# A change to a kernel

A Trainium2 kernel in raw Bass. Each change is traced through the code before it is run; then its result is given, and at the end why.

## The inputs

From the reference program:

~~~python
D_MODEL = 1024
BATCH = 1
SEQ = 256
DEPTH = 2
BRANCH_WIDTH = 512
N_BRANCHES = 3
HEAD_DIM = 64
NSA_HEADS = BRANCH_WIDTH // HEAD_DIM
NSA_KV_GROUPS = 2
NSA_GROUP = NSA_HEADS // NSA_KV_GROUPS
NSA_WIDTH = NSA_HEADS * HEAD_DIM
CMP_LEN = 32
CMP_STRIDE = 16
SLC_BLOCK = 64
SLC_TOPN = 16
WINDOW = 512
CMP_HIDDEN = 256
Q_BLOCK = 128
CONV_WIDTH = BRANCH_WIDTH
CONV_K = 3
RET_HEADS = 4
RET_HEAD_DIM = BRANCH_WIDTH // RET_HEADS
RET_WIDTH = RET_HEADS * RET_HEAD_DIM
RET_CHUNK = 128
ROPE_BASE = 10000.0
D_FF = 3584
N_EXPERTS = 8
TOP_K = 2
N_DENSE = (DEPTH + 1) // 2
N_MOE = DEPTH // 2
LN_EPS = 1e-5
ALPHA = (2.0 * DEPTH) ** 0.25
BETA = (8.0 * DEPTH) ** -0.25
SPLIT_SIZES = (NSA_WIDTH, 6 * NSA_KV_GROUPS * HEAD_DIM, 3 * NSA_HEADS,
               CONV_WIDTH, CONV_WIDTH, CONV_WIDTH,
               RET_WIDTH, RET_WIDTH, RET_WIDTH, RET_WIDTH,
               N_BRANCHES * D_MODEL)
IN_COLS = sum(SPLIT_SIZES)
_drawn_inputs = setup_inputs
def setup_inputs(seed: int = 0) -> dict:
    key = jax.random.key(seed)
    ks = jax.random.split(key, 24)
    f32 = jnp.float32
    def nrm(k, shape, scale):
        return jax.random.normal(k, shape, f32) * scale
    L = DEPTH
    return {
        "x": nrm(ks[0], (BATCH, SEQ, D_MODEL), 1.0),
        "w_in": nrm(ks[1], (L, D_MODEL, IN_COLS), D_MODEL ** -0.5),
        "cmp_pos": nrm(ks[2], (L, 2, CMP_LEN, HEAD_DIM), 0.1),
        "cmp_w1": nrm(ks[3], (L, 2, CMP_LEN * HEAD_DIM, CMP_HIDDEN), (CMP_LEN * HEAD_DIM) ** -0.5),
        "cmp_b1": nrm(ks[4], (L, 2, CMP_HIDDEN), 0.01),
        "cmp_w2": nrm(ks[5], (L, 2, CMP_HIDDEN, HEAD_DIM), CMP_HIDDEN ** -0.5),
        "cmp_b2": nrm(ks[6], (L, 2, HEAD_DIM), 0.01),
        "conv_w": nrm(ks[7], (L, CONV_K, CONV_WIDTH), CONV_K ** -0.5),
        "ret_gn_g": 1.0 + nrm(ks[8], (L, RET_WIDTH), 0.01),
        "ret_gn_b": nrm(ks[9], (L, RET_WIDTH), 0.01),
        "w_br": nrm(ks[10], (L, N_BRANCHES, BRANCH_WIDTH, D_MODEL), BETA * BRANCH_WIDTH ** -0.5),
        "w_out": nrm(ks[11], (L, D_MODEL, D_MODEL), BETA * D_MODEL ** -0.5),
        "ln1_g": 1.0 + nrm(ks[12], (L, D_MODEL), 0.01),
        "ln1_b": nrm(ks[13], (L, D_MODEL), 0.01),
        "ln2_g": 1.0 + nrm(ks[14], (L, D_MODEL), 0.01),
        "ln2_b": nrm(ks[15], (L, D_MODEL), 0.01),
        "ffn_gate": nrm(ks[16], (N_DENSE, D_MODEL, D_FF), D_MODEL ** -0.5),
        "ffn_up": nrm(ks[17], (N_DENSE, D_MODEL, D_FF), D_MODEL ** -0.5),
        "ffn_down": nrm(ks[18], (N_DENSE, D_FF, D_MODEL), BETA * D_FF ** -0.5),
        "moe_router": nrm(ks[19], (N_MOE, D_MODEL, N_EXPERTS), D_MODEL ** -0.5),
        "moe_gate": nrm(ks[20], (N_MOE, N_EXPERTS, D_MODEL, D_FF), D_MODEL ** -0.5),
        "moe_up": nrm(ks[21], (N_MOE, N_EXPERTS, D_MODEL, D_FF), D_MODEL ** -0.5),
        "moe_down": nrm(ks[22], (N_MOE, N_EXPERTS, D_FF, D_MODEL), BETA * D_FF ** -0.5),
    }
def setup_inputs(seed=0):
    import zlib
    import numpy as np
    out = dict(_drawn_inputs(seed))
    spreads = {}
    factors = {'cmp_pos': 8.0,
     'cmp_b1': 41.564,
     'cmp_b2': 37.054,
     'ret_gn_g': 34.754,
     'ret_gn_b': 33.178,
     'ln1_g': 2.925,
     'ln2_g': 3.163,
     'ln2_b': 2.989,
     'ln1_b': 4.248}
    for name, (base, spread) in spreads.items():
        noise = np.random.default_rng([zlib.crc32(name.encode()), seed]).standard_normal(out[name].shape)
        drawn = base * np.exp(spread * noise) if base else spread * noise
        out[name] = __import__('jax').numpy.asarray(drawn.astype(out[name].dtype))
    for name, factor in factors.items():
        out[name] = (out[name] * factor).astype(out[name].dtype)
    return out
~~~

## The kernel

This version passes the check below. Parts that the changes do not touch are left out, as marked.

~~~python
from contextlib import ExitStack
import numpy as np
import concourse.bass as bass
from concourse import mybir
F32 = mybir.dt.float32
F32R = mybir.dt.float32r
BF16 = mybir.dt.bfloat16
I32 = mybir.dt.int32
U32 = mybir.dt.uint32
ALU = mybir.AluOpType
ACT = mybir.ActivationFunctionType
AX_X = mybir.AxisListType.X
P = 128
D = 1024
T = 256
TT = T // P
L = 2
DK = D // P
WB = 512
DH = 64
NH = WB // DH
NG = 2
NR = NH // NG
CL, CS = 32, 16
NC = T // CS - 1
CH = 256
RH = 4
RD = WB // RH
FF = 3584
NB = FF // 512
NE = 8
# ... lines 32 to 37 left out
SUB = 2048
MIX = 46
FFN = 6 * NB
LAYER = MIX + FFN
MOE0 = LAYER + MIX
RING = 3
RAW = 6
NEXT = (0, MIX, LAYER, MOE0)
NSUBS = MOE0 + NE * FFN
PA = (0, 1)
SB = 2
# ... lines 49 to 58 stand in the diff
STEPS = []
for _qt in range(TT):
# ... lines 61 to 66 stand in the diff
BRANCH0 = 24
OUT0 = 42
# ... lines 69 to 75 stand in the diff
S_W = S_B2V + DH
def unit_count(u, who):
    return sum(w == who for w in UNITS[:u + 1])
# ... lines 79 to 91 left out
def trunk(nc, wstream, x, consts, constb, small, ln, router, out):
    with ExitStack() as ctx:
# ... lines 94 to 102 left out
        act_hi = sb("act_hi", [P, DK, T], F32R)
        act_lo = sb("act_lo", [P, DK, T], F32R)
        X = sb("X", [P, TT, D])
        merged = sb("merged", [P, DK, T])
        qT = sb("qT", [P, NH // 2, T])
        kT = sb("kT", [P, 2, NG, T])
        vT = sb("vT", [P, 2, T])
        V = sb("V", [P, 2, TT, P])
        tmp = sb("tmp", [P, 2, T])
        hid = tmp[:, :, :].rearrange("p a t -> p (a t)")
        hidT = sb("hidT", [P, 4, NG * NC])
        hbias = sb("hbias", [P, 4])
# ... lines 115 to 126 left out
        gate = sb("gate", [P, TT, 3 * NH])
        kcT = sb("kcT", [P, NG, NC])
        Vc = sb("Vc", [NC, NG, DH])
        cst = sb("cst", [P, C_W])
        cstf = rg[:, :, :].rearrange("p a t -> p (a t)")[:, 0:B_W]
        cb = sb("cb", [P, B_W], BF16)
        sm = sb("sm", [P, L, S_W])
# ... lines 134 to 144 left out
        PS = ctx.enter_context(nc.psum_tensor("PS", [P, 8, 512], F32))
        ident = cst[:, C_ID:C_ID + P]
# ... lines 147 to 152 left out
        valid = cst[:, C_VALID:C_VALID + TT * NC].rearrange("p (t n) -> p t n", t=TT)
        identb = cb[:, B_ID:B_ID + P]
        maskb = cb[:, B_MASK:B_MASK + 2 * P]
# ... lines 156 to 164 stand in the diff
        silu, hidden = bufA, bufB[:, :, 2:T + 2]
# ... lines 166 to 182 left out
        hi_done, lo_done = sem("hi_done"), sem("lo_done")
        sub_used = sem("sub_used")
        half_unit = sem("half_unit")
        act_free, dve_free = sem("act_free"), sem("dve_free")
# ... lines 187 to 189 left out
        z_hi_rdy, vt_ps, v_rdy = sem("z_hi_rdy"), sem("vt_ps"), sem("v_rdy")
        hid_rdy, ht_ps, hbias_rdy, hidT_rdy, w2_ps, kc_rdy = (
            sem(n) for n in ("hid_rdy", "ht_ps", "hbias_rdy", "hidT_rdy", "w2_ps", "kc_rdy"))
# ... lines 193 to 203 left out
        silu_rdy, hid_ff, hT_hi_rdy, hT_rdy = (sem(n) for n in ("silu_rdy", "hid_ff", "hT_hi_rdy", "hT_rdy"))
# ... lines 205 to 209 left out
        esilu_rdy, ehid_rdy, et_ps, ehT_hi, ehT_rdy, y_hi_rdy, y_rdy, scat_ps, acc_rdy = (
            sem(n) for n in ("esilu_rdy", "ehid_rdy", "et_ps", "ehT_hi", "ehT_rdy", "y_hi_rdy", "y_rdy", "scat_ps", "acc_rdy"))
# ... lines 212 to 246 left out
        def _(pe):
# ... lines 248 to 250 left out
            def fm_unit(bank, slot, chunks, rhs_hi, rhs_lo, nk, cols, middle=None):
                for n, c in enumerate(chunks):
# ... lines 253 to 255 left out
                    for k in range(nk):
                        at = slice(k * cols + c * P, k * cols + (c + 1) * P)
                        wh, wl = w_hi[:, slot, at], w_lo[:, slot, at]
# ... lines 259 to 262 left out
            def tm_block(outs, slot, lhs, ks, cols, first, final, at=0):
                for bank, tok, c0 in outs:
                    o = PS[:, bank, :]
                    for n, k in enumerate(ks):
                        lh, ll = lhs(k, tok)
                        w0 = (at + n) * cols + c0
                        wh, wl = w_hi[:, slot, w0:w0 + 512], w_lo[:, slot, w0:w0 + 512]
                        mm(o, lh, wh, start=(first and n == 0), stop=False)
# ... lines 271 to 281 stand in the diff
                            last.then_inc(sub_used, 1)
                    if t == 0:
                        last.then_inc(tok_ps, 1)
# ... lines 285 to 302 left out
            def mixer(l):
                base = LAYER * l
                def unit_free(u):
                    if u >= 2:
                        w = UNITS[u - 2]
                        pe.wait_ge(act_free if w == "act" else dve_free,
                                   unit_count(NU - 1, w) * l + unit_count(u - 2, w))
                def proj(s, u):
                    sub_ready(base + s)
                    unit_free(u)
# ... lines 313 to 340 stand in the diff
                                                   ident[0:24, 0:24])
                    last.then_inc(vt_ps, 1)
# ... lines 343 to 350 stand in the diff
                    pe.wait_ge(const_rdy, 2)
# ... lines 352 to 366 left out
                def scores(j):
                    kind, qt, g, a = STEPS[j]
                    n = NS * l + j
                    if j:
                        pe.wait_ge(exp_rdy, n)
                    if kind == "cmp":
                        m = cmpb[:, qt, :].unsqueeze(1).broadcast_to([P, NH // 2, NC])
                        o = [PS[:, SB + par, 0:8 * NH].rearrange("p (i n) -> p i n", n=16)[:, :, 0:NC]
                             for par in range(2)]
                        for par in range(2):
                            mm(o[par], identb, m, start=True, stop=False, skip_group_check=True)
# ... lines 378 to 475 left out
                def project_out(s):
                    def lhs(k, t):
# ... lines 478 to 485 left out
                    elif s == OUT0 + 2:
# ... lines 487 to 492 stand in the diff
                        elif j:
# ... lines 494 to 505 stand in the diff
                        ret_values((s - 23) // 2)
                    if s == RET0:
# ... lines 508 to 514 left out
                    if s == RET0 + 2:
                        ret_sums(2)
# ... lines 517 to 525 stand in the diff
                    elif s < OUT0:
                        b, n = divmod(s - BRANCH0, 6)
# ... lines 528 to 533 left out
            def dense():
                f0 = MIX
                def up(b, s, which, first=False):
                    banks = (0, 1) if which == "gate" else (6, 7)
                    for n in range(2):
                        sub_ready(s + n)
                        if not first:
                            pe.wait_ge(silu_rdy if which == "gate" else hid_ff, b * 2 + (n - 1))
                        fm_unit(banks[n], (static[0] + n) % RING, (0, 1), xT_hi, xT_lo, DK,
                                2 * P).then_inc(sub_used, 1)
                    static[0] += 2
                def down(b, s, first=False, final=False):
                    def lhs(k, t):
# ... lines 547 to 554 stand in the diff
                        pe.wait_ge(hT_rdy, 2 * b + n + 1)
                        tm_block(outs, (static[0] + n) % RING, lhs, (2 * n, 2 * n + 1), 1024, first and n == 0,
                                 False).then_inc(sub_used, 1)
                    static[0] += 2
# ... lines 559 to 595 left out
            def gather(i, ks=range(DK)):
                if ks[0] == 0:
                    pe.wait_ge(pick_rdy, i + 1)
                for k in ks:
                    for t in range(TT):
                        last = mm(PS[:, TB + k // 4, (k % 4) * P:(k % 4 + 1) * P], X[:, t, k * P:(k + 1) * P],
                                  pick[:, t, :], start=(t == 0), stop=(t == TT - 1))
                    if k % 4 == 3:
                        last.then_inc(gather_ps, 1)
            def experts():
# ... lines 606 to 612 left out
                def up_half(s, at, bank, n):
                    sub_ready(s)
                    tm_block([(bank, 0, 0)], at % RING, lhs_x, range(4 * n, 4 * n + 4), 512, n == 0,
                             n == 1).then_inc(sub_used, 1)
                def hidden_transposes(n):
                    pe.wait_ge(ehid_rdy, n + 1)
# ... lines 619 to 627 stand in the diff
                        sub_ready(s + h)
                        tm_block([(SB + c, 0, 512 * c) for c in range(2)], (at + h) % RING, lhs_h,
                                 (2 * h, 2 * h + 1), 1024, first and h == 0, final and h == 1).then_inc(sub_used, 1)
                def slots_to_tokens(i):
                    pe.wait_ge(back_rdy, i + 1)
                    pe.wait_ge(acc_rdy, i * 4 + 3)
                    for t in range(TT):
# ... lines 635 to 649 stand in the diff
                        c, t = divmod(n, 2)
# ... lines 651 to 654 left out
                        mm(o, to, y_lo[:, of], start=False, stop=True).then_inc(scat_ps, 1)
                with pe.Fori(0, n_items) as i:
                    s0 = i * FFN + MOE0
                    pe.wait_ge(xe_rdy, i * 2 + 2)
# ... lines 659 to 672 stand in the diff
            to_features(0)
# ... lines 674 to 682 left out
        def _(act):
            activate = nc.scalar.activation
            chain = Chain(act, act_chain)
            def split(at, k=0):
                act.wait_ge(landed[at % RAW], (k + (at // RAW + 1)) * 16)
                if at >= RING:
                    act.wait_ge(sub_used, k * 6 + (at - RING + 1))
                activate(w_hi[:, at % RING], raw[:, at % RAW], ACT.Copy).then_inc(hi_done, 1)
            def norm(n):
# ... lines 692 to 699 left out
                if n < 4:
                    for b in range(4):
                        act.wait_ge(norm_ps, 4 * n + b + 1)
                        t, c = divmod(b, 2)
                        activate(xT_hi[:, 4 * c:4 * c + 4, t * P:(t + 1) * P],
                                 PS[:, NORM_BANKS[b], :].rearrange("p (k t) -> p k t", k=4),
                                 ACT.Copy).then_inc(xT_hi_rdy, 1)
            def load_norm(n):
                act.dma_start(lnp[:, :, :], ln[n - 1].partition_broadcast(P)).then_inc(lnp_in, 16)
            def mixer(l):
                base = LAYER * l
                def pa(u):
# ... lines 712 to 732 stand in the diff
                                         ACT.Copy)
# ... lines 734 to 741 stand in the diff
                    elif s == 15:
                        act.wait_ge(dve_free, unit_count(NU - 1, "dve") * l + unit_count(U_CONV_B + 1, "dve"))
                        activate(act_hi[:, 0:4], bufC[:, :, :], ACT.Copy).then_inc(yB_hi, 1)
# ... lines 745 to 769 left out
                def exps(j):
# ... lines 771 to 778 left out
                    for r in range(NR):
                        last = activate(prob[:, r, 0:w], PS[:, SB + r // 2, (r % 2) * T:(r % 2) * T + w], ACT.Exp,
                                        bias=stat[:, 8 + r:9 + r], scale=DH ** -0.5, accum_out=stat[:, 16 + r:17 + r])
                    last.then_inc(exp_rdy, 1)
                def drain_transposes(j):
# ... lines 784 to 787 left out
                    else:
                        activate(probT[:, 0:512], PS[:, TB, :], ACT.Copy).then_inc(ptA_rdy, 1)
                def drain_group(j):
                    kind, qt, g, a = STEPS[j]
                    act.wait_ge(av_ps, 8 * l + sum(s[0] == "full" for s in STEPS[:j + 1]))
                    activate(act_hi[:, 4 + 2 * g:6 + 2 * g, qt * P:(qt + 1) * P],
                             PS[:, YB, 0:2 * P].rearrange("p (c t) -> p c t", c=2), ACT.Copy).then_inc(yA_hi, 1)
# ... lines 795 to 803 stand in the diff
                    after(s)
                    if s < MIX - 2:
# ... lines 806 to 818 stand in the diff
                            if j - 1 in GROUP_ENDS:
                                drain_group(j - 1)
                            if j < NS:
# ... lines 822 to 827 stand in the diff
                        activate(rv[:, t, :], PS[:, MB, :], ACT.Copy).then_inc(rv_rdy, 1)
                    if s == RET0:
                        load_norm(2 * l + 1)
                    if s == RET0 + 1:
                        act.wait_ge(rs_ps, RH * (l + 1))
                        activate(rkT, rg[:, :, :], ACT.Tanh, scale=0.5).then_inc(tanh_rdy, 1)
# ... lines 834 to 849 left out
                def body(b, k, at):
                    for c in range(6):
                        if c < 2:
                            hidden_half(b, c)
                        elif c < 4:
                            silu_half(b + 1, k * 6 + (at + c), c - 2)
                        split(at + c + RING, k)
# ... lines 857 to 865 left out
            def experts():
                def gather(i):
                    for c in range(2):
                        act.wait_ge(gather_ps, i * 2 + (c + 1))
                        activate(xe_hi[:, 4 * c:4 * c + 4, :], PS[:, TB + c, :].rearrange("p (k t) -> p k t", k=4),
                                 ACT.Copy).then_inc(xe_hi_rdy, 1)
                def silu_block(n, s):
                    act.wait_ge(sub_used, s + 1)
                    activate(silu_e, PS[:, 0, :], ACT.Silu).then_inc(esilu_rdy, 1)
                def hidden_block(n):
                    act.wait_ge(et_ps, n + 1)
                    activate(hT_hi, PS[:, YB, :], ACT.Copy).then_inc(ehT_hi, 1)
# ... lines 878 to 890 stand in the diff
                n_items = act.value_load(table[0:1, NX + 1:NX + 2], min_val=NE, max_val=NI)
# ... lines 892 to 910 stand in the diff
# ... lines 911 to 936 left out
        def _(dve):
            v = nc.vector
            chain = Chain(dve, dve_chain)
            def split(at, k=0):
                dve.wait_ge(hi_done, k * 6 + (at + 1))
                v.tensor_tensor(w_lo[:, at % RING], raw[:, at % RAW], w_hi[:, at % RING],
                                ALU.subtract).then_inc(lo_done, 1)
# ... lines 944 to 991 left out
            def mixer(l):
                base = LAYER * l
                def pa(u):
                    return PS[:, PA[u % 2], :].rearrange("p (c t) -> p c t", c=2)
# ... lines 996 to 1012 left out
                def gated(u, b, c):
# ... lines 1014 to 1018 left out
                    v.scalar_tensor_tensor(tmp[:, :, :], g, 1.0, pa(u), ALU.add, ALU.mult).then_inc(dve_free, 1)
                    dve.wait_ge(dve_free, unit_count(NU - 1, "dve") * l + unit_count(u, "dve"))
                    o = merged[:, c:c + 2]
                    if b == LAST_BRANCH:
                        v.tensor_tensor(o, o, tmp[:, :, :], ALU.add).then_inc(m_rdy, 1)
# ... lines 1024 to 1030 stand in the diff
                            for t in range(TT):
                                last = add_x(2 * l + 1, t, 0)
                            chain.link(last)
                            for t in range(TT):
# ... lines 1035 to 1055 stand in the diff
                        v.tensor_copy(vT[:, 1, :], pa(4)[:, 1, :]).then_inc(dve_free, 1)
                    elif s in (12, 13):
                        c = 2 * (s - 12)
                        dve.wait_ge(act_free, unit_count(NU - 1, "act") * l + unit_count(U_CONV_C + s - 12, "act"))
# ... lines 1060 to 1077 left out
                    elif BRANCH0 <= s < OUT0:
                        b, n = divmod(s - BRANCH0, 6)
# ... lines 1080 to 1086 stand in the diff
                            else:
                                dve.wait_ge(sub_used, base + s + 1)
                            dve.wait_ge(act_free, unit_count(NU - 1, "act") * l + unit_count(u - 2, "act"))
# ... lines 1090 to 1188 left out
                def retained_lower():
# ... lines 1190 to 1204 stand in the diff
                        v.tensor_copy(Vc[:, :, :].rearrange("p g c -> p (g c)"),
                                      PS[0:NC, MB, 64:64 + NG * DH]).then_inc(kc_rdy, 1)
                    j, late = divmod(s + 1 - STEP0, 2)
                    if 0 <= j < NS and not late:
# ... lines 1209 to 1214 stand in the diff
                        if late:
# ... lines 1216 to 1227 left out
                    if s == RET0 + 1:
                        group_norm()
# ... lines 1230 to 1236 stand in the diff
                def hidden_half(b, s, n):
# ... lines 1238 to 1244 left out
                def body(b, k, at):
                    for c in range(6):
                        if c < 2:
                            hidden_half(b, k * 6 + (at + c), c)
                        split(at + c + RING, k)
# ... lines 1250 to 1335 left out
            def gather(i):
                for c in range(2):
                    dve.wait_ge(xe_hi_rdy, i * 2 + (c + 1))
                    v.tensor_tensor(xe_lo[:, 4 * c:4 * c + 4, :], PS[:, TB + c, :].rearrange("p (k t) -> p k t", k=4),
                                    xe_hi[:, 4 * c:4 * c + 4, :], ALU.subtract).then_inc(xe_rdy, 1)
            def experts():
                n_items = dve.value_load(table[0:1, NX + 1:NX + 2], min_val=NE, max_val=NI)
                def hidden_block(n, s):
                    dve.wait_ge(sub_used, s + 1)
                    dve.wait_ge(esilu_rdy, n + 1)
                    v.tensor_tensor(hidden_e, PS[:, 1, :], silu_e, ALU.mult).then_inc(ehid_rdy, 1)
                def lower(n):
                    dve.wait_ge(ehT_hi, n + 1)
# ... lines 1349 to 1361 stand in the diff
                        dve.wait_ge(scat_ps, i * 4 + (n + 1))
                        o = acc[:, t, c * 512:(c + 1) * 512]
                        if n == 0:
                            dve.wait_ge(acc_rdy, i * 4 + 1)
                        v.scalar_tensor_tensor(o, PS[:, SCATTER[n], :], wts[:, t, bass.ds(i, 1)], o, ALU.mult,
                                               ALU.add).then_inc(acc_rdy, 1)
# ... lines 1368 to 1374 left out
                with dve.Fori(0, n_items) as i:
                    s0 = i * FFN + MOE0
                    for t in range(TT):
                        last = v.tensor_scalar(back[:, t, :], iota, slots[:, t, bass.ds(i, 1)], None, ALU.is_equal)
# ... lines 1379 to 1398 stand in the diff
            v.memset(bufB[:, :, 0:2], 0.0)
# ... lines 1400 to 1415 left out
def host_layout(a):
# ... lines 1417 to 1422 left out
    subs = []
    for l in range(L):
        w = a["w_in"][l]
        q, kv, ng, rest = w[:, :512], w[:, 512:1280], w[:, 1280:1304], w[:, 1304:]
        ngp = np.zeros((D, 256), np.float32)
        ngp[:, :24] = ng
# ... lines 1429 to 1440 stand in the diff
            br = [rows(a["w_br"][l, b][:, c * 512:(c + 1) * 512], 4).reshape(P, SUB) for c in range(2)]
            subs += [g[0], g[1], br[0], g[2], g[3], br[1]]
# ... lines 1443 to 1445 left out
        if l == 0:
            gate, up, down = a["ffn_gate"][0], a["ffn_up"][0], a["ffn_down"][0]
# ... lines 1448 to 1459 left out
    def wide(w):
        return rows(w, DK).reshape(P, 2, DK // 2, NB, 512).transpose(3, 1, 0, 2, 4).reshape(NB, 2, P, SUB)
# ... lines 1462 to 1470 stand in the diff
    assert t == NSUBS
# ... lines 1472 to 1474 left out
        for kv in range(2):
# ... lines 1476 to 1492 left out
def constants():
# ... lines 1494 to 1499 left out
        at = C_DEC + 256 * h
# ... lines 1501 to 1508 left out
    c[:, C_TRI8:C_TRI8 + NE * NE] = np.tril(np.ones((NE, NE)), -1).reshape(-1)
    q = np.arange(T).reshape(TT, P).T
# ... lines 1511 to 1516 stand in the diff
    b[:, B_CMP:B_CMP + TT * NC] = np.where(ok, 0, NEG).reshape(P, -1)
# ... lines 1518 to 1535 left out
~~~

## The check

Each version is built for the chip and then run in the instruction-level simulator with its race detector on. The run must end, and the outputs must be finite and agree with the reference within bounds. A version can fail by a data race, a semaphore race, a deadlock, NaN or inf, wrong values, a read of memory that it has not written, or a refusal by the build. The simulator fills memory that was never written with NaN and refuses most reads of bytes that still belong to an earlier tile.

## Change 1, to the kernel above

~~~diff
--- before.py
+++ after.py
@@ -49,10 +49,10 @@
 TB = 4
 YB = 6
 MB = 7
-ZM = 79
+ZS, ZN = 82, NG * NC + 1
 NORM_BANKS = (0, 1, 6, 7)
 SCATTER = (YB, MB, TB, TB + 1)
-UNITS = (["act"] * 2 + ["dve"] + ["act"] + ["dve"] + ["act"] + ["act"] * 2 + ["dve"] * 2 + ["dve"] * 2
+UNITS = (["dve"] + ["act"] * 3 + ["dve"] + ["act"] + ["act"] * 2 + ["dve"] * 2 + ["dve"] * 2
          + ["dve"] * 4 + ["act"] * 2 + ["act"] * 2 + (["act"] * 2 + ["dve"] * 2) * 6)
 NU = len(UNITS)
 U_CONV_C, U_CONV_H, U_CONV_B, U_RQ, U_RK, U_RV, U_RG, U_BR = 6, 8, 10, 12, 14, 16, 18, 20
@@ -61,6 +61,8 @@
     STEPS += [("full", _qt, 0, 0), ("cmp", _qt, None, None), ("full", _qt, 0, 1), ("full", _qt, 1, 0),
               ("full", _qt, 1, 1)]
 NS = len(STEPS)
+HEAD = {0: 0, 1: 1, 3: 2, 5: 3, 7: 4, 9: 5}
+COMPRESS = (2, 4, 6, 8)
 STEP0 = 10
 RET0 = STEP0 + 2 * NS + 1
 GROUP_ENDS = [j for j, s in enumerate(STEPS) if s[0] == "full" and s[3] == 1]
@@ -69,7 +71,8 @@
 FIRST_BRANCH, MID_BRANCH, LAST_BRANCH = 0, 1, 2
 C_ID, C_DEC, C_COS, C_SIN, C_IOTA, C_IOTA8, C_TRI8, C_VALID = 0, 128, 1152, 1408, 1664, 1792, 1800, 1864
 C_ONES = C_VALID + TT * NC
-C_W = C_ONES + NC
+C_FOLD = C_ONES + NC
+C_W = C_FOLD + ZN
 B_ID, B_MASK, B_CMP, B_LT, B_ONE = 0, 128, 384, 384 + TT * NC, 512 + TT * NC
 B_W = B_ONE + 128
 S_POS, S_B1, S_W2K, S_W2V, S_B2K, S_CONV, S_GNG, S_GNB, S_B2V = 0, 256, 260, 516, 644, 645, 657, 661, 665
@@ -156,9 +159,10 @@
         cmpb = cb[:, B_CMP:B_CMP + TT * NC].rearrange("p (t n) -> p t n", t=TT)
         before = cb[:, B_LT:B_LT + P]
         ones = cb[:, B_ONE:B_ONE + P]
-        z_hi = act_hi[:, :, :].rearrange("p a t -> p (a t)")[:, 0:6 * P]
-        z_lo = act_lo[:, :, :].rearrange("p a t -> p (a t)")[:, 0:6 * P]
-        zg_hi, zg_lo = (z.rearrange("p (g m) -> p g m", g=6) for z in (z_hi, z_lo))
+        fold = cst[0:ZS, C_FOLD:C_FOLD + ZN]
+        z = act_hi[:, :, :].rearrange("p a t -> p (a t)")[:, 0:12 * P].rearrange(
+            "p (v r h g q) -> p h v g r q", h=2, v=2, g=3, r=8)
+        zs = act_hi[:, :, :].rearrange("p a t -> p (a t)")[:, 0:12 * P].rearrange("p (v r c) -> p v r c", v=2, r=8)
         rqT, rkT, rvT = bufA, bufB[:, :, 2:T + 2], bufC
         inn = kT[:, :, :, :].rearrange("p a g t -> p (a g t)")[:, 0:768].rearrange("p (b c) -> p b c", b=2)
         onorm = qT[:, :, :].rearrange("p a t -> p (a t)").rearrange("p (t c) -> p t c", t=TT)
@@ -271,11 +275,13 @@
                         mm(o, lh, wl, start=False, stop=False)
                         last = mm(o, ll, wh, start=False, stop=(final and n == len(ks) - 1))
                 return last
-            def last_pair(s, lhs, outs, ks, cols):
+            def last_pair(s, lhs, outs, ks, cols, b=None):
                 for t in range(TT):
                     for n in range(2):
                         if t == 0:
                             sub_ready(s + n)
+                            if b is not None:
+                                pe.wait_ge(hT_rdy, 2 * b + n + 1)
                         last = tm_block([o for o in outs if o[1] == t], (s + n) % RING, lhs, ks[n], cols,
                                         cols == 512 and n == 0, n == 1)
                         if t == TT - 1:
@@ -313,28 +319,24 @@
                     fm_unit(PA[u % 2], (base + s) % RING, (0,) if u == 5 else (0, 1), xT_hi, xT_lo, DK, 2 * P,
                             lambda: attention_between(s)).then_inc(sub_used, 1)
                 def compress(s):
-                    kv, half = (s - 4) // 2, s % 2
+                    kv, half = divmod(COMPRESS.index(s), 2)
                     sub_ready(base + s)
-                    if s == 4:
+                    if s == COMPRESS[0]:
                         pe.wait_ge(dve_free, unit_count(NU - 1, "dve") * l + 1)
                     slot = (base + s) % RING
-                    o = PS[0:ZM, YB, kv * CH:(kv + 1) * CH]
+                    o = PS[0:ZS, YB, kv * CH:(kv + 1) * CH]
                     for j in range(8):
-                        jj = 8 * half + j
-                        def z(a):
-                            return a[:, kv * P + jj:kv * P + jj + 8 * (ZM - 1) + 1:8]
+                        parts = zs[:, kv, j, half:half + ZS]
                         wh, wl = (w[:, slot, j * CH:(j + 1) * CH] for w in (w_hi, w_lo))
-                        mm(o, z(z_hi), wh, start=(jj == 0), stop=False)
-                        mm(o, z(z_hi), wl, start=False, stop=False)
-                        last = mm(o, z(z_lo), wh, start=False, stop=(jj == 15))
+                        mm(o, parts, wh, start=(half == 0 and j == 0), stop=False)
+                        last = mm(o, parts, wl, start=False, stop=(half == 1 and j == 7))
                     last.then_inc(sub_used, 1)
                 def values_to_tokens():
                     pe.wait_ge(act_free, unit_count(NU - 1, "act") * l + unit_count(5, "act"))
                     pe.wait_ge(dve_free, unit_count(NU - 1, "dve") * l + unit_count(4, "dve"))
-                    pe.wait_ge(kc_rdy, l + 1)
                     for a in range(2):
                         for t in range(TT):
-                            nc.tensor.transpose(PS[:, MB, (2 * a + t) * P:(2 * a + t + 1) * P],
+                            nc.tensor.transpose(PS[:, TB + 1, (2 * a + t) * P:(2 * a + t + 1) * P],
                                                 vT[:, a, t * P:(t + 1) * P], ident)
                     for t in range(TT):
                         last = nc.tensor.transpose(PS[:, TB, t * 24:(t + 1) * 24], ngT[:, t * P:(t + 1) * P],
@@ -343,8 +345,8 @@
                 def hidden_to_features():
                     pe.wait_ge(hid_rdy, l + 1)
                     for n in range(4):
-                        last = nc.tensor.transpose(PS[:, MB, n * ZM:(n + 1) * ZM], hid[0:ZM, n * P:(n + 1) * P],
-                                                   ident[0:ZM, 0:ZM])
+                        last = mm(PS[:, MB, n * ZN:(n + 1) * ZN], hid[0:ZS, n * P:(n + 1) * P], fold,
+                                  start=True, stop=True)
                     last.then_inc(ht_ps, 1)
                 def compressed_kv():
                     pe.wait_ge(const_in, 16 * 3)
@@ -487,6 +489,8 @@
                         last_pair(base + s, lhs, [(SB + 1, 0, 0), (TB + 1, 1, 0)], (range(4), range(4, 8)), 512)
                 def attention_between(s):
                     j, late = divmod(s - STEP0, 2)
+                    if s == STEP0:
+                        values_to_tokens()
                     if 0 <= s - STEP0 <= 2 * NS:
                         if late:
                             transposes(j)
@@ -494,12 +498,10 @@
                             weighted(j - 1)
                 pe.wait_ge(xT_rdy, TT * 2 * (2 * l + 1))
                 for s in range(MIX):
-                    if s == 9:
+                    if s == 10:
                         hidden_to_features()
-                    if s == 10:
+                    if s == 11:
                         compressed_kv()
-                    if s == 11:
-                        values_to_tokens()
                     if STEP0 <= s < STEP0 + 2 * NS and (s - STEP0) % 2 == 0:
                         scores((s - STEP0) // 2)
                     if s in (23, 25):
@@ -517,9 +519,9 @@
                         ret_sums(3)
                     if s == RET0 + 4:
                         ret_to_features()
-                    if s < 4:
-                        proj(s, s)
-                    elif s < 8:
+                    if s in HEAD:
+                        proj(s, HEAD[s])
+                    elif s in COMPRESS:
                         compress(s)
                     elif s < BRANCH0:
                         proj(s, s - 4)
@@ -547,8 +549,7 @@
                         return act_hi[:, k, t * P:(t + 1) * P], act_lo[:, k, t * P:(t + 1) * P]
                     outs = [(SB + 2 * t + c, t, 512 * c) for t in range(TT) for c in range(2)]
                     if final:
-                        pe.wait_ge(hT_rdy, 2 * b + 2)
-                        last_pair(s, lhs, outs, ((0, 1), (2, 3)), 1024)
+                        last_pair(s, lhs, outs, ((0, 1), (2, 3)), 1024, b)
                         return
                     for n in range(2):
                         sub_ready(s + n)
@@ -619,9 +620,6 @@
                     for c in range(4):
                         last = nc.tensor.transpose(PS[:, YB, c * P:(c + 1) * P], hidden_e[:, c * P:(c + 1) * P], ident)
                     last.then_inc(et_ps, 1)
-                def up(s, at):
-                    for h in range(2):
-                        up_half(s + h, at + h, 1, h)
                 def down(n, s, at, first, final):
                     pe.wait_ge(ehT_rdy, n + 1)
                     for h in range(2):
@@ -635,15 +633,15 @@
                         last = nc.tensor.transpose(PS[:, MB, t * P:(t + 1) * P], back[:, t, :], ident)
                     last.then_inc(bt_ps, 1)
                 def body(n, s, at, item=None):
-                    first = item is not None
-                    up(s, at)
-                    if first:
+                    pe.wait_ge(esilu_rdy, n + 1)
+                    up_half(s, at, 0, 0)
+                    up_half(s + 1, at + 1, 0, 1)
+                    if item is not None:
                         slots_to_tokens(item)
-                    pe.wait_ge(esilu_rdy, n + 1)
-                    up_half(s + 2, at + 2, 0, 0)
                     hidden_transposes(n)
-                    up_half(s + 3, at + 3, 0, 1)
-                    down(n, s + 4, at + 4, first, False)
+                    up_half(s + 2, at + 2, 1, 0)
+                    up_half(s + 3, at + 3, 1, 1)
+                    down(n, s + 4, at + 4, item is not None, False)
                 def scatter(i):
                     pe.wait_ge(bt_rdy, i + 1)
                     for n in range(4):
@@ -659,14 +657,14 @@
                     up_half(s0, MOE0, 0, 0)
                     up_half(s0 + 1, MOE0 + 1, 0, 1)
                     scatter(i)
-                    body(i * NB, s0 + 2, MOE0 + 2, i)
+                    up_half(s0 + 2, MOE0 + 2, 1, 0)
+                    up_half(s0 + 3, MOE0 + 3, 1, 1)
+                    body(i * NB, s0 + 4, MOE0 + 4, i)
                     with pe.Fori(1, NB - 1) as b:
-                        body(i * NB + b, s0 + b * 6 + 2, MOE0 + 2)
+                        body(i * NB + b, s0 + b * 6 + 4, MOE0 + 4)
                     n = i * NB + (NB - 1)
-                    up(s0 + (FFN - 4), MOE0 + 2)
-                    gather(i + 1, range(DK // 2))
                     hidden_transposes(n)
-                    gather(i + 1, range(DK // 2, DK))
+                    gather(i + 1)
                     down(n, s0 + (FFN - 2), MOE0 + 4, False, True)
                 pe.wait_ge(xe_rdy, n_items * 2 + 2)
                 scatter(n_items)
@@ -712,21 +710,26 @@
                     return PS[:, PA[u % 2], :].rearrange("p (c t) -> p c t", c=2)
                 def after(s):
                     sub = OUT0 > s >= BRANCH0
-                    if not (s in (0, 1, 2, 3, 7, 9, 10, 11, 15, 20, 21, 22, 23) or sub):
+                    if not (s in (0, 1, 3, 5, 8, 9, 10, 11, 15, 20, 21, 22, 23) or sub):
                         return
                     act.wait_ge(hi_done, base + s + RING)
+                    if s == 0:
+                        for kv in range(2):
+                            last = activate(z[:, 0, kv, 2].rearrange("p r q -> p q r"),
+                                            sm[:, l, S_POS + kv * P:S_POS + (kv + 1) * P].rearrange(
+                                                "p (q r) -> p q r", r=8), ACT.Copy)
+                        last.then_inc(z_hi_rdy, 1)
                     act.wait_ge(sub_used, base + s + 1)
-                    if s < 2:
-                        activate(qT[:, 2 * s:2 * s + 2], pa(s), ACT.Copy).then_inc(act_free, 1)
-                    elif s == 2:
-                        for kv in range(2):
-                            activate(zg_hi[:, 3 * kv + 2, :], sm[:, l, S_POS + kv * P:S_POS + (kv + 1) * P], ACT.Copy)
+                    if s in (1, 3):
+                        c = s - 1
+                        activate(qT[:, c:c + 2], pa(HEAD[s]), ACT.Copy).then_inc(act_free, 1)
+                    elif s == 0:
                         for g in range(NG):
                             for par in range(2):
-                                last = activate(zg_hi[par * DH:(par + 1) * DH, g::3, :],
-                                                pa(2)[g * DH:(g + 1) * DH, :, par::2], ACT.Copy)
-                        last.then_inc(z_hi_rdy, 1)
-                    elif s == 3:
+                                activate(z[par * DH:(par + 1) * DH, 0, :, g].rearrange("p v r q -> p v q r"),
+                                         pa(0)[g * DH:(g + 1) * DH, :, par::2].rearrange("p v (q r) -> p v q r", r=8),
+                                         ACT.Copy).then_inc(z_hi_rdy, 1)
+                    elif s == 5:
                         for g in range(NG):
                             for half in range(2):
                                 activate(kT[half * DH:(half + 1) * DH, 0, g, :], pa(3)[g * DH:(g + 1) * DH, 0, :],
@@ -734,8 +737,8 @@
                         activate(vT[:, 0, :], pa(3)[:, 1, :], ACT.Copy).then_inc(act_free, 1)
                     elif s == 9:
                         activate(ngT[:, :], pa(5)[0:3 * NH, 0, :], ACT.Tanh, scale=0.5).then_inc(act_free, 1)
-                    elif s == 7:
-                        activate(hid[0:ZM, :], PS[0:ZM, YB, :], ACT.Copy).then_inc(hid_rdy, 1)
+                    elif s == 8:
+                        activate(hid[0:ZS, :], PS[0:ZS, YB, :], ACT.Copy).then_inc(hid_rdy, 1)
                     elif s in (10, 11):
                         c = 2 * (s - 10)
                         activate(bufA[:, c:c + 2], pa(s), ACT.Copy).then_inc(act_free, 1)
@@ -795,9 +798,7 @@
                 def after_hidden():
                     act.wait_ge(hbias_rdy, l + 1)
                     for n in range(4):
-                        off = ZM * n + 32 * (n // 2)
-                        last = activate(hidT[:, n, :].rearrange("p (g c) -> p g c", g=NG),
-                                        PS[:, MB, off:off + 32].rearrange("p (g c) -> p g c", g=NG)[:, :, 0:NC], ACT.Gelu_apprx_tanh,
+                        last = activate(hidT[:, n, :], PS[:, MB, n * ZN:n * ZN + NG * NC], ACT.Gelu_apprx_tanh,
                                         bias=hbias[:, n:n + 1])
                     last.then_inc(hidT_rdy, 1)
                 for s in range(MIX):
@@ -806,13 +807,8 @@
                         split(base + s + RING)
                     if l == 1 and s == OUT0:
                         act.dma_start(wr, router).then_inc(wr_in, 16)
-                    if s == 8:
+                    if s == 9:
                         after_hidden()
-                    if s == 10:
-                        act.wait_ge(vt_ps, l + 1)
-                        activate(V[:, :, :, :].rearrange("p a t c -> p (a t c)"), PS[:, MB, :], ACT.Copy)
-                        activate(gate[:, :, :].rearrange("p t c -> p (t c)"), PS[:, TB, 0:TT * 24], ACT.Copy,
-                                 bias=0.5, scale=0.5).then_inc(v_rdy, 1)
                     if STEP0 - 1 <= s <= STEP0 + 2 * NS:
                         j, late = divmod(s + 1 - STEP0, 2)
                         if late:
@@ -822,6 +818,12 @@
                                 drain_transposes(j)
                         elif j < NS:
                             exps(j)
+                    if s == STEP0 - 1:
+                        act.wait_ge(vt_ps, l + 1)
+                        activate(gate[:, :, :].rearrange("p t c -> p (t c)"), PS[:, TB, 0:TT * 24], ACT.Copy,
+                                 bias=0.5, scale=0.5)
+                        activate(V[:, :, :, :].rearrange("p a t c -> p (a t c)"), PS[:, TB + 1, :],
+                                 ACT.Copy).then_inc(v_rdy, 1)
                     if s in (22, 24):
                         t = (s - 22) // 2
                         act.wait_ge(rvt_ps, TT * l + t + 1)
@@ -878,13 +880,13 @@
                 def body(n, k, s, item=None):
                     for c in range(6):
                         if c == 2:
+                            act.wait_ge(ehid_rdy, n + 1)
+                            silu_block(n + 1, s + 1)
                             if item is not None:
                                 act.wait_ge(bt_ps, item + 1)
                                 activate(backT, PS[:, MB, 0:T], ACT.Copy).then_inc(bt_rdy, 1)
                             hidden_block(n)
-                        split(MOE0 + 2 + c + RING, k)
-                        if c == 3:
-                            silu_block(n + 1, s + c)
+                        split(MOE0 + 6 + c, k)
                 activate(y_hi, cst[:, 0:D], ACT.Copy, scale=0.0).then_inc(y_hi_rdy, 2)
                 gather(0)
                 act.wait_ge(table_rdy, 1)
@@ -892,19 +894,19 @@
                 activate(backT, cst[:, 0:T], ACT.Copy, scale=0.0).then_inc(bt_rdy, 1)
                 with act.Fori(0, n_items) as i:
                     s0 = i * FFN + MOE0
-                    split(MOE0 - 1 + RING, i * NB)
-                    split(MOE0 + RING, i * NB)
-                    split(MOE0 + 1 + RING, i * NB)
+                    split(MOE0 + 2, i * NB)
+                    split(MOE0 + 3, i * NB)
                     silu_block(i * NB, s0 + 1)
-                    body(i * NB, i * NB, s0 + 2, i)
+                    split(MOE0 + 4, i * NB)
+                    split(MOE0 + 5, i * NB)
+                    body(i * NB, i * NB, s0 + 4, i)
                     with act.Fori(1, NB - 1) as b:
-                        body(i * NB + b, i * NB + b, s0 + b * 6 + 2)
+                        body(i * NB + b, i * NB + b, s0 + b * 6 + 4)
                     k = i * NB + (NB - 1)
-                    split(MOE0 + 2 + RING, k)
-                    split(MOE0 + 3 + RING, k)
                     hidden_block(k)
+                    split(MOE0 + 6, k)
                     gather(i + 1)
-                    split(MOE0 + 4 + RING, k)
+                    split(MOE0 + 7, k)
                     act.wait_ge(sub_used, s0 + FFN)
                     for c in range(2):
                         activate(y_hi[:, c * 512:(c + 1) * 512], PS[:, SB + c, :], ACT.Copy).then_inc(y_hi_rdy, 1)
@@ -1024,7 +1026,7 @@
                         dve.wait_ge(m_rdy, 4 * l + c // 2 + 1)
                     else:
                         chain.link(v.tensor_tensor(o, o, tmp[:, :, :], ALU.add))
-                def after(s):
+                def after(s, ms=(0, 1)):
                     if s >= OUT0:
                         if s == OUT0 + 1:
                             dve.wait_ge(sub_used, base + s + 1)
@@ -1035,21 +1037,25 @@
                                 last = stats(2 * l + 1, t, 0)
                             chain.link(last)
                         return
-                    dve.wait_ge(lo_done, base + s + RING)
-                    if s in (2, 8, 12, 13, 14, 15, 16, 17, 18, 19):
+                    dve.wait_ge(lo_done, base + s + RING - (ms == (0,)))
+                    if s == 0:
+                        dve.wait_ge(z_hi_rdy, 5 * l + 1)
+                        for kv in range(2):
+                            hi, lo = (z[:, h, kv, 2].rearrange("p r q -> p q r") for h in range(2))
+                            v.tensor_tensor(lo, sm[:, l, S_POS + kv * P:S_POS + (kv + 1) * P].rearrange(
+                                "p (q r) -> p q r", r=8), hi, ALU.subtract)
+                    if s in (0, 7, 12, 13, 14, 15, 16, 17, 18, 19):
                         dve.wait_ge(sub_used, base + s + 1)
-                    if s == 2:
-                        dve.wait_ge(z_hi_rdy, l + 1)
-                        for kv in range(2):
-                            v.tensor_tensor(zg_lo[:, 3 * kv + 2, :], sm[:, l, S_POS + kv * P:S_POS + (kv + 1) * P],
-                                            zg_hi[:, 3 * kv + 2, :], ALU.subtract)
+                    if s == 0:
                         for g in range(NG):
                             for par in range(2):
-                                q = slice(par * DH, (par + 1) * DH)
-                                last = v.tensor_tensor(zg_lo[q, g::3, :], pa(2)[g * DH:(g + 1) * DH, :, par::2],
-                                                       zg_hi[q, g::3, :], ALU.subtract)
+                                hi, lo = (z[par * DH:(par + 1) * DH, h, :, g].rearrange("p v r q -> p v q r")
+                                          for h in range(2))
+                                dve.wait_ge(z_hi_rdy, 5 * l + 2 * g + par + 2)
+                                last = v.tensor_tensor(lo, pa(0)[g * DH:(g + 1) * DH, :, par::2].rearrange(
+                                    "p v (q r) -> p v q r", r=8), hi, ALU.subtract)
                         last.then_inc(dve_free, 1)
-                    elif s == 8:
+                    elif s == 7:
                         for g in range(NG):
                             for half in range(2):
                                 v.tensor_copy(kT[half * DH:(half + 1) * DH, 1, g, :], pa(4)[g * DH:(g + 1) * DH, 0, :])
@@ -1080,7 +1086,7 @@
                         if n not in (2, 5):
                             return
                         half = n // 5
-                        for m in range(2):
+                        for m in ms:
                             u = U_BR + 8 * b + 2 + 4 * half + m
                             if m == 0:
                                 dve.wait_ge(half_unit, 6 * l + 2 * b + half + 1)
@@ -1190,15 +1196,13 @@
                     dve.wait_ge(yC_hi, l + 1)
                     v.tensor_tensor(act_lo[:, 0:4], bufC[:, :, :], act_hi[:, 0:4], ALU.subtract).then_inc(yC_lo, 1)
                 for s in range(MIX):
-                    after(s)
-                    if s == 8:
+                    after(s, (1,) if s == RET0 + 4 else (0, 1))
+                    if s == 9:
                         dve.wait_ge(ht_ps, l + 1)
-                        for kv in range(2):
-                            o = PS[:, MB, 2 * ZM * kv:2 * ZM * (kv + 1)].rearrange("p (c n) -> p c n", c=2)
-                            last = v.tensor_tensor(hbias[:, 2 * kv:2 * kv + 2], o[:, :, 32 * (kv + 1)],
-                                                   sm[:, l, S_B1 + 2 * kv:S_B1 + 2 * kv + 2], ALU.add)
+                        o = PS[:, MB, 0:4 * ZN].rearrange("p (c n) -> p c n", c=4)
+                        last = v.tensor_tensor(hbias[:, :], o[:, :, NG * NC], sm[:, l, S_B1:S_B1 + 4], ALU.add)
                         last.then_inc(hbias_rdy, 1)
-                    if s == 9:
+                    if s == 10:
                         dve.wait_ge(w2_ps, l + 1)
                         v.tensor_scalar(kcT[:, :, :].rearrange("p g n -> p (g n)"), PS[:, MB, 0:NG * NC],
                                         sm[:, l, S_B2K:S_B2K + 1], None, ALU.add)
@@ -1209,6 +1213,7 @@
                         maxima(j)
                     if s == RET0 + 3:
                         retained()
+                        after(s + 1, (0,))
                     if s < MIX - 2:
                         split(base + s + RING)
                     if 0 <= j <= NS:
@@ -1230,7 +1235,7 @@
                     if s == RET0 + 2:
                         dve.wait_ge(tanh_rdy, l + 1)
                         chain.link(v.scalar_tensor_tensor(rkT, rkT, 1.0, rg[:, :, :], ALU.add, ALU.mult))
-                    if s == RET0 + 3:
+                    if s == RET0 + 4:
                         retained_lower()
             def dense():
                 f0 = MIX
@@ -1349,13 +1354,13 @@
                     v.tensor_tensor(hT_lo, PS[:, YB, :], hT_hi, ALU.subtract).then_inc(ehT_rdy, 1)
                 def body(n, k, s, item=None):
                     for c in range(6):
-                        if c == 1:
-                            hidden_block(n, s + 1)
+                        if c == 1 and item is not None:
+                            add_scattered(item, (2, 3))
                         if c == 2:
                             lower(n)
-                        if c == 3 and item is not None:
-                            add_scattered(item, (2, 3))
-                        split(MOE0 + 2 + c + RING, k)
+                        if c == 4:
+                            hidden_block(n + 1, s + 3)
+                        split(MOE0 + 6 + c, k)
                 def add_scattered(i, ns):
                     for n in ns:
                         c, t = divmod(n, 2)
@@ -1379,20 +1384,20 @@
                     last.then_inc(back_rdy, 1)
                     dve.wait_ge(gather_ps, i * 2 + 2)
                     picks(i + 1)
-                    split(MOE0 - 1 + RING, i * NB)
-                    split(MOE0 + RING, i * NB)
+                    split(MOE0 + 2, i * NB)
+                    split(MOE0 + 3, i * NB)
+                    split(MOE0 + 4, i * NB)
                     add_scattered(i, (0, 1))
-                    split(MOE0 + 1 + RING, i * NB)
-                    body(i * NB, i * NB, s0 + 2, i)
+                    split(MOE0 + 5, i * NB)
+                    hidden_block(i * NB, s0 + 3)
+                    body(i * NB, i * NB, s0 + 4, i)
                     with dve.Fori(1, NB - 1) as b:
-                        body(i * NB + b, i * NB + b, s0 + b * 6 + 2)
+                        body(i * NB + b, i * NB + b, s0 + b * 6 + 4)
                     k = i * NB + (NB - 1)
-                    hidden_block(k, s0 + (FFN - 3))
-                    split(MOE0 + 2 + RING, k)
                     lower(k)
-                    split(MOE0 + 3 + RING, k)
+                    split(MOE0 + 6, k)
                     gather(i + 1)
-                    split(MOE0 + 4 + RING, k)
+                    split(MOE0 + 7, k)
                     lower_y(i + 1)
                 add_scattered(n_items, range(4))
                 dve.wait_ge(acc_rdy, n_items * 4 + 5)
@@ -1429,12 +1434,13 @@
         conv_b, conv_c, conv_h = rest[:, :512], rest[:, 512:1024], rest[:, 1024:1536]
         ret, mg = rest[:, 1536:3584], rest[:, 3584:].reshape(D, 3, D)
         first = list(cut(np.concatenate([q, kv, ngp], 1), DK))
-        subs += first[:4]
+        compress = []
         for kv_ in range(2):
             w1 = a["cmp_w1"][l, kv_].reshape(16, P, CH)
             for h in range(2):
-                subs.append(w1[8 * h:8 * h + 8].transpose(1, 0, 2).reshape(P, SUB))
-        subs += first[4:]
+                compress.append(w1[8 * h:8 * h + 8].transpose(1, 0, 2).reshape(P, SUB))
+        subs += [first[2], first[0], compress[0], first[1], compress[1], first[3], compress[2], first[4], compress[3],
+                 first[5]]
         subs += list(cut(np.concatenate([conv_c, conv_h, conv_b, ret], 1), DK))
         for b in (1, 0, 2):
             g = cut(mg[:, b], DK)
@@ -1462,9 +1468,9 @@
     for e in range(NE):
         g, u = wide(a["moe_gate"][0, e]), wide(a["moe_up"][0, e])
         d = a["moe_down"][0, e].reshape(NB, 2, 2, P, D).transpose(0, 1, 3, 2, 4).reshape(NB, 2, P, SUB)
-        order = [g[0]]
+        order = [g[0], u[0]]
         for b in range(NB):
-            order += [u[b], g[b + 1], d[b]] if b + 1 < NB else [u[b], d[b]]
+            order += [g[b + 1], u[b + 1], d[b]] if b + 1 < NB else [d[b]]
         for two in order:
             stream[t:t + 2] = two
             t += 2
@@ -1511,6 +1517,9 @@
     ok = q[:, :, None] >= (np.arange(NC) * CS + CL - 1)[None, None, :]
     c[:, C_VALID:C_VALID + TT * NC] = ok.reshape(P, -1)
     c[:, C_ONES:C_ONES + NC] = 1
+    for h in range(2):
+        for j in range(ZN):
+            c[48 * h + 16 * (j // NC) + j % NC, C_FOLD + j] = 1
     b = np.zeros((P, B_W), np.float32)
     b[:, B_ID:B_ID + P] = np.eye(P)
     b[:, B_MASK + P:B_MASK + 2 * P] = np.where(i[None, :] <= i[:, None], 0, NEG)
~~~

### Trace

1. Hunks in the diff's order.
 - Constants: `ZS, ZN = 82, NG * NC + 1`, so ZN = 31. `UNITS` now starts dve, act×3, dve, act. New names are `HEAD`, `COMPRESS` and `C_FOLD`.
 - Views: `z` and `zs` lie over 1536 columns of `act_hi`, replacing `z_hi` and `z_lo`.
 - PE: `last_pair` gains a wait on `hT_rdy`. `compress` runs on YB, the fold matmul goes to MB, and the value transposes go to TB+1. Attention preparation moves by sub, and the expert order changes.
 - ACT: `after`, `after_hidden`, the V drain and the expert loop change.
 - DVE: `after(s, ms)`, `hbias`, `retained_lower` and the expert loop change.
 - Host: the sub order and the fold constant change.

2. Does `z` address the right windows? 12·128 = 1536 = 2·8·2·3·16, so q = 16 and c = 48h + 16g + q. Column m of the even/odd half-tokens is 8q + r. The old operand was m = jj + 8n with jj = 8·half + j, which gives r = j and q = n + half. `zs[:, kv, j, half:half + ZS]` is that shift. The position row is 32 + 48h, and the largest column read is 82 (h=1, g=2, q=2), which the position lo write covers. Every column read is written.

3. Does the fold recover hidden? `fold[48h + 16(j//15) + j%15, j] = 1`. For j = 0, 14, 15, 29, 30 the rows are 0, 14, 16, 30, 32, plus 48 for the lo part; the last is 80 < 82. The product `hid.T @ fold` has 31 columns, with column 30 the position term. `hbias` reads `o[:, :, NG * NC]`, which is column 30, and `hidT` reads 30 columns from n·31. Four pieces end at 124 of 512 columns. Rows 0–81 of `hid` are all copied from YB. Each fold matmul is complete with start and stop on disjoint columns, so clearing bits costs nothing.

4. YB accumulation: `COMPRESS` gives (kv,half) = (0,0), (0,1), (1,0), (1,1). The second `start` clears the bank's bits only after kv 0 has finished. Its data remains, as the Trainium skill states that `first_mm` clears bits and not data.

5. Host order against units: subs 0,1,3,5,7,9 carry first[2], [0], [1], [3], [4], [5], and `HEAD` gives u0…u5. The q halves use c = s−1 = 0, 2. Free order: u0 dve (1), u1–u3 act (1–3), u4 dve (2), u5 act (4). ACT drains at 1, 3, 5, 9 and DVE at 0, 7, in that order. These agree.

6. `z_hi_rdy` rises five times per layer: one for positions and one for each (g,par). DVE waits for 5l+1, then 5l+2…5l+5; layer 1 ends at 10. The lo writes end in `dve_free`, and compress at s=2 waits for it. Each lo piece follows its own hi piece.

7. Can DVE read bank 0 while ACT still reads it? Yes. After the first increment, DVE reads `pa(0)[0:64]` for par 0 while ACT may read the same partitions for par 1. Formerly one increment followed all four ACT reads. Both are reads, so no bytes or ordering of values change, and SBUF outputs are disjoint. The Trainium skill states that ScalarE and VectorE reads of one bank and quadrant collide on the chip, reads included. Whether the detector counts two reads is not shown. This place stays open as a risk.

8. Does ACT's early position write hit a live reader of `act_hi`? In layer 1 it follows the norm, whose `norm_ps` wait covers PE's earlier matmuls. DVE's lo write follows `z_hi_rdy`. Where `sm` is first awaited is left out; the old code's printed `after` had no such wait either.

9. Attention start. PE s=10: fold, `scores(0)`, then `values_to_tokens` inside the projection, then s=11 `compressed_kv`. ACT s=9: split 12 (needs sub 9 used), `after_hidden`, `exps(0)`, V drain. DVE s=9: `hbias`, then `maxima(0)`; s=10 waits `w2_ps`. Each wait is met by an earlier PE item; sub 10's lo was split at DVE s=7. There is no cycle. The removed `kc_rdy` wait guarded MB, and the transposes now use TB+1. `v_rdy` still follows both copies. Old `exps(0)` also preceded this drain, so `exp_rdy` never covered it; the line inside `transposes` is left out.

10. DVE `after(35, (0,))` at s=34 runs before `split(base + 37)`, so lo_done is base+37. The wait is base + 35 + 3 − 1 = base+37, met by earlier splits. PE's sub 35 needs only lo 35. At s=35 the m=1 part runs with base+38 available. `retained_lower` follows before s=36 is needed.

11. Dense final: `last_pair` waits 2b+1 before n=0 and 2b+2 before n=1, all at t=0, so both hold for t=1.

12. Expert counts: 4 + 6·6 + 2 = 42 subs on host and PE. The splits are 4 + 36 + 2 = 42; the tail makes positions 42 and 43, the next item's 0 and 1. Slots: final down 40 mod 3 = 1, written as 4 mod 3 = 1.
 First block: silu(0) after sub 1, `hidden_block` after sub 3; PE takes subs 4, 5, then transposes(0) after `ehid_rdy`. ACT waits `ehid_rdy` 1, so `silu_e` is free, then sub 5. DVE's split 5 precedes its hidden block.
 Middle: split 8 waits sub 6's lo and matmuls, which split 6 fed. DVE `hidden_block(n+1)` at c=4 waits sub 7 and `esilu`; split 10 then feeds the next body.
 Last: block 6's hidden waits sub 37; then transposes, gather and down 40, 41. Split 7 waits for sub 40, which follows gather.

13. Expert banks. Bank 0 is rewritten after `esilu_rdy`, and bank 1 after `ehid_rdy`. Scatter's YB and MB are drained by `acc_rdy` i·4+3 in `slots_to_tokens`, before `hidden_transposes`. TB and TB+1 are read by `add_scattered(item, (2, 3))` before `lower`, and its `ehT_rdy` gates down, well before gather. These reuses are ordered.

14. The forecast is a narrow pass. Indices, counts and wait cycles close. The riskiest new access is the overlapped reading of bank 0 in step 7: the per-piece line `dve.wait_ge(z_hi_rdy, 5 * l + 2 * g + par + 2)` closes the data dependence but not the simultaneous reads. If two reads count as a bank conflict, that is the first failure, in layer 0 at s=0.

Verdict before the run: it passes the check (chance of passing: 60 in 100).

### Result

The version failed with a data race.

~~~text
PsumBankConflict: PSUM bank conflict (core 0): DVE READ(PS) and the earlier Activation READ(PS) both use PSUM bank 0, partitions 0-31, and nothing orders them: the earlier instruction is Activation instruction #11 and engine DVE is only synchronized with Activation instructions through #10.
Prior Instruction I-6348 : ACT Activation out=[dt.float32r@act_hi_set+131072:[[2048, 64], [768, 2], [1, 16], [96, 8]]] in=[dt.float32@PS_set+1:[[4096, 64], [2, 256]], 0, 1, 0] func=ActivationFunctionType.Copy  update:S[z_hi_rdy]++1
Current Instruction I-7462 : DVE TensorTensor wait:S[z_hi_rdy]>=2 out=[dt.float32r@act_hi_set+48:[[2048, 64], [768, 2], [1, 16], [96, 8]]] in=[dt.float32@PS_set:[[4096, 64], [2, 256]], dt.float32r@act_hi_set:[[2048, 64], [768, 2], [1, 16], [96, 8]]] op=AluOpType.subtract 
~~~

## Trying a fix

Step 7 named this risk: Activation's read at `PS_set+1` is the first group's `par` 1 piece, and DVE's wait of 2 covers only its `par` 0 piece. DVE must await all four bank-0 pieces, count `5 * l + 5`; the early position split can stay.

~~~diff
--- before.py
+++ after.py
@@ -1052,5 +1052,5 @@
                                 hi, lo = (z[par * DH:(par + 1) * DH, h, :, g].rearrange("p v r q -> p v q r")
                                           for h in range(2))
-                                dve.wait_ge(z_hi_rdy, 5 * l + 2 * g + par + 2)
+                                dve.wait_ge(z_hi_rdy, 5 * l + 5)
                                 last = v.tensor_tensor(lo, pa(0)[g * DH:(g + 1) * DH, :, par::2].rearrange(
                                     "p v (q r) -> p v q r", r=8), hi, ALU.subtract)
~~~

Each layer adds one position increment and four piece increments, so 5 and then 10 cover every Activation read of `pa(0)` before DVE reads it. Activation needs nothing from these DVE subtractions to finish its pieces, so no cycle arises. The remaining risk is a fault this one hid: the removed `kc_rdy` wait may also have ordered `kcT` before the compressed scores, whose own wait would stand in left-out lines. Chance of passing: 77 in 100.

The patched version failed with a data race.

~~~text
RaceCondition: Single-core race (core 0)
READ(kcT) without proper synchronization with prior op WRITE(kcT) which is DVE instruction #38, but this READ is only synchronized with DVE instructions through #37.
Prior Instruction I-7519 : DVE TensorScalarPtr wait:S[w2_ps]>=1 out=[dt.float32@kcT_set:[[30, 128], [1, 30]]] in=[dt.float32@PS_set+3584:[[4096, 128], [1, 30]], dt.float32@sm_set+644:[[1458, 128], [1, 1]]] op0=AluOpType.add reverse0=False op1=AluOpType.bypass reverse1=False apply_transpose=False is_tensor_scalar_addr=False is_scalar_tensor_tensor=False is_tensor_tensor_scan=False negate_second_output=False 
Current Instruction I-757 :  PE Matmult out=[dt.float32@PS_set+1024:[[4096, 128], [1, 15]]] in=[dt.float32@kcT_set:[[30, 64], [1, 15]], dt.float32@qT_set:[[1024, 64], [1, 128]]] start_tensor_calc=False stop_tensor_calc=False tile_size=(64, 128) tile_position=(0, 0) 
~~~

### A second try, on top of the first

The bank 0 conflict is gone and a fault that it hid now shows. PE's matmul reads `kcT` for 15 columns, which is `NC`, into `PS_set+1024`, bank `SB`: the first `cmp` step. It is synchronized with DVE through #37, while DVE #38 writes `kcT`. The old `values_to_tokens` waited for `kc_rdy` at s=11, ahead of `scores(1)` at s=12. The change moved it to s=10 and deleted that wait. `exp_rdy` 1 reaches back only to `maxima(0)`, issued at DVE s=9, before the `kcT` write at s=10. Restoring the wait at s=10 would deadlock, because `w2_ps` comes from `compressed_kv` at s=11. The `cmp` branch of `scores` must await count `l + 1`, which also covers the `Vc` copy and frees MB for `ret_values`.

~~~diff
--- before.py
+++ after.py
@@ -373,4 +373,5 @@
                         pe.wait_ge(exp_rdy, n)
                     if kind == "cmp":
+                        pe.wait_ge(kc_rdy, l + 1)
                         m = cmpb[:, qt, :].unsqueeze(1).broadcast_to([P, NH // 2, NC])
                         o = [PS[:, SB + par, 0:8 * NH].rearrange("p (i n) -> p i n", n=16)[:, :, 0:NC]
~~~

`kc_rdy` rises once a layer, after the `kcT` and `Vc` writes, so `l + 1` orders every compressed score behind both. PE has issued `compressed_kv` at s=11 before it waits at s=12, and DVE reaches the copy before `maxima(1)`, so no cycle arises; the second `cmp` step finds the count met. A later race in the retention part or the expert loop may still be hidden, but steps 10 to 13 found those orders closed. Chance of passing: 83 in 100.

The patched version passed the check.

The run confirms both waits; the patched version was not run on a chip. "DVE must await all four bank-0 pieces" is too strong: the `g` 0 subtractions need only the two pieces on partitions 0 to 63, count `5 * l + 3`. The patch cures both faults but adds that order, giving up the safe overlap of the `g` 0 subtractions with the `g` 1 copies. The first try's forecast guessed at a `kc_rdy` wait in left-out lines; the second run showed `kcT` unguarded. What the second try says of how far `exp_rdy` reaches, and of MB in `ret_values`, rests on left-out lines; the message shows only that PE's order ended at DVE #37.

## Why change 1 failed

The Trainium skill's page on PSUM states that a ScalarE read beside a VectorE read in one bank and quadrant raises `PSUM_COLLISION` and gives wrong data. That rule decides the first fault. Before the change, one `z_hi_rdy` increment followed all four ACT copies. A run on a chip can end with that error and wrong values (not run).

The second fault is an ordinary read after write across engines: PE needs a wait that reaches DVE's write. `pe.wait_ge(kc_rdy, l + 1)` in `values_to_tokens` gave it before the change.

The trace in hindsight. Step 7 found the place and stated the rule, yet answered "Can DVE read bank 0 while ACT still reads it?" with "Yes". That answer is false. So is its reason, "Both are reads, so no bytes or ordering of values change": by the rule that the step itself states, two such reads collide and can return wrong data. Step 14 still ranked it as a risk below a pass.

Step 9 is too narrow: "The removed `kc_rdy` wait guarded MB" leaves out that it also held PE back until `kcT` was written. The second run reported that race, and the patched version puts the wait back in `scores` before the "cmp" step.

Step 12 misstates one number. `split(MOE0 + 8, k)` waits for `sub_used` at k·6 + MOE0 + 6, which with k = 0 is subs through 5 and not 6.

To carry over. When one increment after several ScalarE reads of a PSUM bank is split into an increment per piece, check that the VectorE read released by each piece shares no bank and quadrant with a ScalarE read still to come, since read against read collides. When a wait is removed, list every later access that it ordered, and not only the buffer beside it.
